# A change to a kernel

A Trainium2 kernel in raw Bass. Each change is traced through the code before it is run; then its result is given, and at the end why.

## The inputs

From the reference program:

~~~python
D_MODEL = 1024
BATCH = 1
SEQ = 512
DEPTH = 2
HEAD_DIM = 64
H_A = D_MODEL // HEAD_DIM
KV_A = 4
G_A = H_A // KV_A
WINDOW_A = 128
BLOCK_A = 128
H_B = D_MODEL // HEAD_DIM
DILATED_GROUPS = ((128, 1), (512, 4), (2048, 16))
N_GROUPS_B = len(DILATED_GROUPS)
BLOCK_B = 64
D_FF = -(-8 * D_MODEL // (3 * 256)) * 256
RMS_EPS = 1e-6
NEG = -1e30
DEPTH_2 = 1
CTX_LEN = 256
GRID_W = 64
H_M = 8
D_HM = 64
W_M = H_M * D_HM
H_R = 8
D_HR = 64
W_R = H_R * D_HR
MIX_W = W_M + W_R
W_LORA = 64
A_LORA = 64
G_LORA = 128
CONV_K = 3
CONV_CH = 2 * W_M + 3 * W_R
SECTION_WIDTHS = (W_M, W_M, W_R, W_R, W_R, W_M, W_M, 4 * H_M, W_LORA, W_LORA, A_LORA, G_LORA)
IN_COLS = sum(SECTION_WIDTHS)
SPLIT_POINTS = tuple(int(v) for v in np.cumsum(SECTION_WIDTHS)[:-1])
CHUNK = 64
N_GROUPS = 4
E_PER_GROUP = 8
N_EXPERTS = N_GROUPS * E_PER_GROUP
TOP_K_IN_GROUP = 2
D_EXPERT = 512
MOE_BLOCK = 256
ALPHA = (2.0 * DEPTH_2) ** 0.25
BETA = (8.0 * DEPTH_2) ** -0.25
DECAY_SCALE = math.exp(-0.5)
def setup_inputs(seed=0):
    out = dict(first_inputs(seed))
    for name, value in second_inputs(seed + 1).items():
        if name != "x":
            out[name + "_2"] = value
    return out
def setup_inputs(seed=0):
    import zlib
    import numpy as np
    out = dict(_drawn_inputs(seed))
    spreads = {}
    factors = {'norm_mix': 3.337,
     'sink_a': 21.344,
     'ctx_2': 3.955,
     'c_ctx_2': 3.542,
     'm_bias_i_2': 14.157,
     'm_bias_f_2': 2.698,
     'm_norm_w_2': 4.641,
     'r_kk_2': 138.409,
     'r_ka_2': 3.158,
     'r_norm_w_2': 4.119,
     'r_norm_b_2': 19.394,
     'ln2_b_2': 2.823,
     'rt_g_b_2': 19.681,
     'rt_e_b_2': 14.563}
    for name, (base, spread) in spreads.items():
        noise = np.random.default_rng([zlib.crc32(name.encode()), seed]).standard_normal(out[name].shape)
        drawn = base * np.exp(spread * noise) if base else spread * noise
        out[name] = jnp.asarray(drawn.astype(out[name].dtype))
    for name, factor in factors.items():
        out[name] = (out[name] * factor).astype(out[name].dtype)
    return out
~~~

## The kernel

This version passes the check below. Parts that the changes do not touch are left out, as marked.

~~~python
from contextlib import ExitStack
import numpy as np
import concourse.bass as bass
from concourse import mybir
F32 = mybir.dt.float32
F32R = mybir.dt.float32r
U32 = mybir.dt.uint32
ALU = mybir.AluOpType
ACT = mybir.ActivationFunctionType
AX = mybir.AxisListType
P = 128
D = 1024
# ... lines 13 to 15 left out
DH = 64
# ... lines 17 to 30 left out
class Weights:
# ... lines 32 to 34 left out
        self.at, self.split, self.whole_units = 0, 0, 0
# ... lines 36 to 61 left out
    def feed(self, sp, units, ahead=RING, first=0):
# ... lines 63 to 75 left out
        for i in range(max(first, whole * RING), last):
# ... lines 77 to 98 left out
class Normed:
    NAMES = ("h_hi_ready", "h_lo_ready", "summed", "mean_ready", "root_ready", "rstd_ready", "turned", "columns_ready")
    def __init__(self, ctx, nc, c, x, h, gain, name, columns=0, fresh=False):
        self.c, self.x, self.h, self.gain, self.columns, self.fresh = c, x, h, gain, columns, fresh
        self.squares = ctx.enter_context(nc.sbuf_tensor(f"{name}_squares", [P, 2, T], F32)) if fresh else None
# ... lines 104 to 173 left out
def ffn_stage(nc, c, w, h, x, gain, name, next_gain=None, ahead=1):
    with ExitStack() as ctx:
        def sb(n, shape, dt=F32):
            return ctx.enter_context(nc.sbuf_tensor(f"{name}_{n}", shape, dt))
# ... lines 178 to 186 left out
        bank = c.bank
        units = U_GATE_UP + U_DOWN
        with nc.Block() as block:
# ... lines 190 to 196 left out
            def _(pe):
                def gate_up(first, j, i):
                    unit = w.parts(pe, j, first + i)
                    if first + i >= 2:
                        pe.wait_ge(whole_ready, j * RING + (first + i - 1))
                    for half in range(2):
                        for k in range(DC):
                            b = (half * DC + k) * P
                            if first + i == 0 and half == 0:
# ... lines 206 to 290 left out
class ContextNorm:
# ... lines 292 to 294 left out
        self.c, self.src, self.parts, self.rows, self.scale, self.shift, self.kept = c, src, parts, rows, scale, shift, kept
# ... lines 296 to 339 left out
    def place(self, act):
        for k in range(DC):
            act.wait_ge(self.scaled, k + 1)
            act.activation(self.src[:, k, :], self.src[:, k, :], ACT.Identity, bias=self.shift(k), scale=self.scale(k)).then_inc(self.placed, 1)
            if k >= 1:
                self.high(act, k - 1)
        self.high(act, DC - 1)
# ... lines 347 to 349 left out
def out_stage(nc, c, w, o, parts, x, name, kept=None, context=None):
    BANKS = 7 if context else 8
    with ExitStack() as ctx:
# ... lines 353 to 355 left out
        bank = c.bank
        if context:
            context.use(more)
        with nc.Block() as block:
            @block.sync
            def _(sp):
# ... lines 362 to 364 left out
                if context:
                    w.feed(sp, U_OUT - 1)
                    context.store(sp)
                    w.feed(sp, U_OUT, first=U_OUT - 1)
# ... lines 369 to 376 left out
            def _(act):
# ... lines 378 to 384 left out
                for m_ in range(DC):
                    if context and m_ == 3:
                        context.root(act)
                    if context and m_ == 4:
                        context.place(act)
# ... lines 390 to 436 left out
    bank = c.bank
# ... lines 438 to 512 left out
class Modulation:
    NAMES = ("cleared", "spread_ready", "pick_ready", "rows_turned", "strips_added", "mod_ready", "mod1_ready")
    def __init__(self, ctx, nc, c, w, cond, bias, mod, mod1):
        def sb(n, shape):
            return ctx.enter_context(nc.sbuf_tensor(f"ada_{n}", shape, F32))
# ... lines 518 to 520 left out
        self.spread, self.pick, self.rows = sb("spread", [P, DC, ADA_WIDE]), sb("pick", [P, ADA_WIDE]), sb("rows", [P, self.n_out * P])
# ... lines 522 to 541 left out
        rows = self.rows[:, :].rearrange("p (m q i) -> p q m i", q=ADA_TILES, i=ADA_WIDE)
# ... lines 543 to 557 left out
class PairItem:
    def __init__(self, heads, slopes, dist, scores, values, out):
        self.heads, self.slopes, self.dist, self.scores, self.values, self.out = heads, slopes, dist, scores, values, out
        self.keys = dist.shape[-1]
def attention_stage(nc, c, w, items, name, sink, project=None, modulation=None):
# ... lines 563 to 568 left out
    with ExitStack() as ctx:
        def sb(n, shape):
            return ctx.enter_context(nc.sbuf_tensor(f"{name}_{n}", shape, F32))
# ... lines 572 to 583 left out
        per = project.chunks if project else 0
        pairs = project.pairs if project else 0
        in_pair = N // pairs if pairs else N + 1
        def S(i, half):
# ... lines 588 to 599 left out
        with nc.Block() as block:
# ... lines 601 to 618 left out
            def _(pe):
# ... lines 620 to 638 left out
                def values(i):
                    it = items[i]
                    pe.wait_ge(probT_ready, 2 * i + 2)
                    if i >= 1:
                        pe.wait_ge(out_copied, i)
                    n = it.keys // P
                    for t in range(n):
                        for half in HALVES:
                            m = pe.matmul(O[half * DH:(half + 1) * DH, 0:P], it.values[half][t], probT[:, half, t * P:(t + 1) * P],
                                          start=(t == 0), stop=(t == n - 1))
                    m.then_inc(out_done, 1)
                for j in range(per):
                    pair_chunk(0, j)
                for i in range(N + LAG + 1):
                    chunks = chunks_after(i)
                    if i < N:
# ... lines 655 to 659 left out
                        for parts in it.scores:
                            for half, (lhs, rhs, at) in enumerate(parts):
                                m = pe.matmul(S(i, half)[:, at:at + rhs.shape[-1]], lhs, rhs, start=True, stop=True)
                        m.then_inc(scores_done, 1)
                    if LAG + 1 <= i:
                        values(i - LAG - 1)
# ... lines 666 to 679 left out
            def _(dve):
# ... lines 681 to 700 left out
                for i in range(N + LAG + 1):
                    if i < N:
# ... lines 703 to 706 left out
                        for half in HALVES:
                            dve.tensor_tensor_reduce(prob[:, i % SB, half, 0:it.keys], S(i, half)[:, 0:it.keys], it.dist, -it.slopes[half],
# ... lines 709 to 711 left out
                        if sink is not None:
                            at = it.heads[0]
                            dve.tensor_tensor(sunk[:, i, :], sink[:, at:it.heads[1] + 1:it.heads[1] - at], top[:, i, :],
# ... lines 715 to 758 left out
def attention_a_items(q, k_, v, dist, o):
    items = []
    for m in range(DC):
        heads = [m // 4 * 8 + m % 4 + 4 * half for half in range(2)]
        kvs = [m // 4 * 2 + half for half in range(2)]
        rows = [slice(half * DH, (half + 1) * DH) for half in range(2)]
        for b in range(TT):
            first, last = max(0, b - 1), min(TT, b + 2)
            off = (first - b + 1) * P
            keys = (last - first) * P
            items.append(PairItem(heads, [slopes()[h] for h in heads], dist[:, off:off + keys],
                                  [[(q[r, m, b * P:(b + 1) * P], k_[r, m // 4, first * P:last * P], 0) for r in rows]],
                                  [[v[:, t, kv * DH:(kv + 1) * DH] for t in range(first, last)] for kv in kvs],
                                  o[:, m, b * P:(b + 1) * P]))
    return items
def attention_b_items(qk, v, dist, o):
    items = []
    for m in range(DC):
        heads = [2 * m, 2 * m + 1]
        rows = [slice(half * DH, (half + 1) * DH) for half in range(2)]
        cols = [slice(h * DH, (h + 1) * DH) for h in heads]
        buf = qk[m % 2]
        for r in range(TT):
            tile = slice(r * P, (r + 1) * P)
            items.append(PairItem(heads, [slopes()[h] for h in heads],
# ... lines 784 to 881 left out
NH = 8
CTX = 256
TA = CTX + T
# ... lines 885 to 915 left out
        for to, of in self.loads:
# ... lines 917 to 977 left out
SIDE = (0, 32)
# ... lines 979 to 981 left out
    def step(ins, wait=True):
# ... lines 983 to 989 left out
class Gates:
# ... lines 991 to 996 left out
        g.bm, g.rows = self.b, (self.low, self.reset, self.m)
    def use(self, semaphores):
        (self.dve_step, self.neg_ready, self.exp_ready, self.ln_ready, self.pre_ready, self.post_ready, self.turned, self.cleared) = semaphores
    def vector(self, dve):
# ... lines 1001 to 1016 left out
        for side, rev in ((slice(0, 32), False), (slice(32, GR), True)):
            if not rev:
                step(dve.tensor_tensor_scan(self.m[side, :], self.low[side, :], u.li[side, :], 0.0, ALU.add, ALU.max))
                step(dve.tensor_tensor_scan(self.b[side, :], self.reset[side, :], self.low[side, :], 0.0, ALU.mult, ALU.add))
            else:
                for lo, hi, init in ((0, CTX, 0.0), (CTX, TA, self.m[side, 0:1])):
                    def back(x):
                        return x[side, lo:hi][:, ::-1]
# ... lines 1025 to 1029 left out
        for d in range(2):
            side = slice(SIDE[d], SIDE[d] + 8)
            end = 0 if d else P - 1
            step(dve.tensor_copy(small[side, 1, :], g.bm[side, end:TA:P]))
            for before, tile in zip(ORDER[d], ORDER[d][1:]):
                at = before * P + end
                step(dve.tensor_copy(small[side, 0, tile:tile + 1], self.m[side, at:at + 1]))
# ... lines 1037 to 1056 left out
def project_in_stage(nc, c, w, h, u, pads, entry, gates, constants):
# ... lines 1058 to 1079 left out
    with nc.Block() as block:
# ... lines 1081 to 1096 left out
        def _(pe):
            entry.tensor(pe)
            for n, (kind, m) in enumerate(items):
# ... lines 1100 to 1104 left out
                first = P // 2 if kind == "lf" else 0
                wide = P // 2 if kind in ("la", "li", "lf") else P
                parts = [(lat(n), slice(CTX, TA))] + ([(con(n), slice(0, CTX))] if kind not in ("mo", "lg") else [])
                for dst, toks in parts:
                    if n == 0 and toks.start == 0:
                        pe.wait_ge(entry.loaded, 16 * len(entry.loads))
                    for k in range(DC):
                        if n == 0 and toks.start == CTX:
                            pe.wait_ge(entry.h_lo_ready, k + 1)
                        b = (q % 2 * DC + k) * P + first
# ... lines 1115 to 1236 left out
def mlstm_stage(nc, c, u, g, hsum):
    with ExitStack() as ctx:
        def sb(n, shape):
            return ctx.enter_context(nc.sbuf_tensor(f"ml_{n}", shape, F32))
        ktm, kw, expo = g.ktm, g.kw, g.expo
        sc, hout = g.sc, g.hout
        state = sb("state", [P, 2, MC, DH + 1])
# ... lines 1244 to 1255 left out
        with nc.Block() as block:
            @block.tensor
            def _(pe):
# ... lines 1259 to 1285 left out
                for n, (d, p, t) in enumerate(steps):
# ... lines 1287 to 1289 left out
                    if t >= 2:
# ... lines 1291 to 1298 left out
                        for e in range(4):
# ... lines 1300 to 1302 left out
                            for q in range(2):
                                rows = slice(q * DH, q * DH + DH)
                                mm = pe.matmul(out[q], g.qi[rows, d, e, lt:lt + P], state[rows, d, e, :], start=False, stop=True)
# ... lines 1306 to 1326 left out
            def _(dve):
                dve.memset(state[:, :, :, :], 0.0).then_inc(state_step, 1)
# ... lines 1329 to 1353 left out
                for n, (d, p, t) in enumerate(steps):
# ... lines 1355 to 1370 left out
                    if t >= 2:
                        for q in range(2):
# ... lines 1373 to 1387 left out
                            hs = hsum[:, t - 2, :].rearrange("p (m a e) -> p a m e", a=2, e=DH)[:, q, :, :]
                            dve.tensor_tensor(hs, hs, hout[:, i % 2, :, :], ALU.add).then_inc(h_added, 1)
                            dve.wait_ge(h_added, i + 1)
                    if p < TAT - 1:
                        dve.wait_ge(gain_done, n + 1)
                        dve.tensor_tensor(state[:, d, :, :], state[:, d, :, :],
                                          g.decay[:, d, :, t:t + 1].broadcast_to([P, MC, DH + 1]), ALU.mult).then_inc(state_step, 1)
                        dve.wait_ge(state_step, 2 * n + 3)
                        dve.tensor_tensor(state[:, d, :, :], state[:, d, :, :],
# ... lines 1397 to 1399 left out
def rwkv_prepare_stage(nc, c, u, r, f):
    N = 2 * MC
    RB = 2
    with ExitStack() as ctx:
        def sb(n, shape):
            return ctx.enter_context(nc.sbuf_tensor(f"rp_{n}", shape, F32))
# ... lines 1406 to 1417 left out
        heads = early[:, 2 * TA + 2 * T + MC * TA:2 * TA + 2 * T + MC * TA + MC * P].rearrange("p (m q) -> p m q", q=P)
# ... lines 1419 to 1434 left out
        with nc.Block() as block:
# ... lines 1436 to 1443 left out
            def _(pe):
# ... lines 1445 to 1466 left out
                def spread_root(m):
# ... lines 1468 to 1471 left out
                    pe.matmul(c.wide[3][:, 0:T], heads[:, m, :], rn[:, 0:T], start=True, stop=True)
                    pe.matmul(c.wide[3][:, T:TA], heads[:, m, :], rn[:, T:TA], start=True, stop=True).then_inc(spread, 1)
# ... lines 1474 to 1516 left out
            def _(act):
# ... lines 1518 to 1538 left out
                def values(t):
                    act.wait_ge(turned, t + 1)
                    act.copy(r.vtm[:, t, :], c.bank[6 + t % 2][:, :]).then_inc(v_copied, 1)
# ... lines 1542 to 1561 left out
                for i in range(N):
# ... lines 1563 to 1566 left out
                    if i in (3, 4, 5):
                        values(2 * i - 6)
                        values(2 * i - 5)
# ... lines 1570 to 1572 left out
            def _(dve):
# ... lines 1574 to 1631 left out
                dve.tensor_copy(heads.rearrange("p m (a q) -> p (m a) q", a=2), c.ident[:, 0:P:16].unsqueeze(2).broadcast_to([P, 2 * MC, DH])).then_inc(heads_ready, 1)
# ... lines 1633 to 1677 left out
def rwkv_stage(nc, c, r, f, masks, hsum, mixed, mo, room):
    with ExitStack() as ctx:
        def sb(n, shape, dt=F32):
            return ctx.enter_context(nc.sbuf_tensor(f"rw_{n}", shape, dt))
        both = range(2)
        G = [nc.alloc_sbuf_tensor_at("rw_G0", [P, 2, NH, 4 * P], F32, offset=room.ring_at), sb("G1", [P, 2, NH, 4 * P])]
        F = [nc.alloc_sbuf_tensor_at("rw_F0", [P, 2, MC, 4, P], F32, offset=room.x_at), sb("F1", [P, 2, MC, 4, P])]
        X, XT = [sb(f"X{d}", [P, 2, NH, DH]) for d in both], [sb(f"XT{d}", [P, 2, NH, DH]) for d in both]
        full = [sb(f"full{d}", [P, NH, P]) for d in both]
        Q = [sb(f"Q{d}", [P, NH, DH]) for d in both]
        tm = [sb(f"tm{d}", [P, 2, DM]) for d in both]
        base, U = [sb(f"base{d}", [P, NH, DH]) for d in both], [sb(f"U{d}", [P, NH, DH]) for d in both]
        baseT = [base[d][:, :, :].rearrange("p h e -> p (h e)").rearrange("p (m t) -> p m t", t=P) for d in both]
        S, S2 = [sb(f"S{d}", [P, MC, DH]) for d in both], [sb(f"S2{d}", [P, MC, DH]) for d in both]
        sq, st = base[0][:, :, :].rearrange("p h e -> p (h e)"), sb("st", [P, TT, 4, NH])
# ... lines 1693 to 1695 left out
        fresh = c.semaphores("rw", [f"{n}{d}" for n in names for d in both] + ["norm_step", "var_ready", "root_ready", "normed", "turned", "mixed", "masks_loaded"])
# ... lines 1697 to 1702 left out
        side = [c.bank[4:6], c.bank[6:8]]
        half = [slice(0, DH), slice(DH, P)]
# ... lines 1705 to 1707 left out
        def place(h):
            return h % 2 * 4 + h // 2
# ... lines 1710 to 1713 left out
        def source(d):
            return d
        def by_four(bank, at):
            return bank[:, at:at + 4 * DH].rearrange("p (h t) -> p h t", h=4)
        with nc.Block() as block:
            @block.sync
            def _(sp):
                for p in range(TAT):
                    for d in both:
                        if p >= 2:
                            sp.wait_ge(gain_done[d], p - 1)
                        sp.dma_start(F[d][:, p % 2, :, :, :], f.scratch[d, tile(p, d)]).then_inc(loaded[p % 2][d], 16)
# ... lines 1726 to 1729 left out
            def _(pool):
# ... lines 1731 to 1736 left out
                def diagonal(p, d, g):
# ... lines 1738 to 1740 left out
                    for b in both:
                        pool.tensor_copy(full[d][half[b], group(g), half[b]], XT[d][half[b], p % 2, group(g), :]).then_inc(diagonal_ready[d], 1)
                pool.wait_ge(masks_loaded, 16 * len(masks.loads))
                for d in both:
                    fill(0, d)
                for d in both:
                    fill(1, d)
                for p in range(TAT):
                    for d in both:
                        pool.wait_ge(filled[d], 2 * min(p + 2, TAT))
                    for g in range(2):
                        for d in both:
                            diagonal(p, d, g)
                    if p + 2 < TAT:
                        for d in both:
                            pool.wait_ge(diagonal_ready[d], 4 * (p + 1))
                        for d in both:
                            fill(p + 2, d)
            @block.tensor
            def _(pe):
                def starts(p, d):
                    pe.wait_ge(loaded[p % 2][d], 16 * (p // 2 + 1))
                    if p >= 2:
                        pe.wait_ge(s_ready[d], p)
                    elif p == 1:
                        pe.wait_ge(mixed_ready, MC)
                    for h in range(NH):
                        rows, m = half[h % 2], h // 2
                        for b in both:
                            mm = pe.matmul(side[d][h % 2][half[b], m * DH:(m + 1) * DH], F[d][rows, p % 2, m, 0, half[b]],
                                           F[d][rows, p % 2, m, 2, half[b]], start=True, stop=True)
                    mm.then_inc(au_done[d], 1)
                def pairs(p, d, m):
                    if m == 0:
                        pe.wait_ge(x_started[d], 2 * (p + 1))
                    else:
                        pe.wait_ge(pair_masked[d], p * NH + 2 * m)
                    for part in range(2):
                        for h in (2 * m, 2 * m + 1):
                            rows = half[h % 2]
                            ar = F[d][rows, p % 2, m, 0:2, :].rearrange("p a t -> p (a t)")
                            mm = pe.matmul(side[d][h % 2][:, 2 * P * part:2 * P * (part + 1)], F[d][rows, p % 2, m, 2 + part, :], ar, start=True, stop=True)
                            if part == 1:
                                mm.then_inc(pair_done[d], 1)
                def q_step(p, k, d, g):
                    n = step_no(p, k, g)
                    if k == 1:
                        pe.wait_ge(x_started[d], 2 * (p + 1))
                        pe.wait_ge(pair_masked[d], p * NH + 4 * g + 4)
                    else:
                        pe.wait_ge(x_ready[d], step_no(p, k - 1, g) + 1)
                    if n >= 1:
                        pe.wait_ge(q_ready[d], n)
                    for e in range(4):
                        h = 4 * g + e
                        dst = QB[d][:, e * DH:(e + 1) * DH]
                        if k < LAST:
                            for b in both:
                                mm = pe.matmul(dst[half[b]], G[d][half[b], p % 2, h, half[b]], X[d][half[b], p % 2, h, :], start=True, stop=True)
                        else:
                            a = source(d)
                            mm = pe.matmul(dst[half[1 - a]], G[d][half[a], p % 2, h, half[1 - a]], X[d][half[a], p % 2, h, :], start=True, stop=True)
                    mm.then_inc(q_done[d], 1)
                def xx_step(p, k, d, g):
                    n = step_no(p, k, g)
                    pe.wait_ge(q_ready[d], n + 1)
                    if k == 1:
                        pe.wait_ge(xt_started[d], 4 * p + 2 * g + 2)
                    if n >= 1:
                        pe.wait_ge(x_ready[d], n)
                    for e in range(4):
                        h = 4 * g + e
                        x, xt = XB[d][:, e * DH:(e + 1) * DH], XB[d][:, (4 + e) * DH:(5 + e) * DH]
                        if k < LAST:
                            for b in both:
                                pe.matmul(xt[half[b]], Q[d][half[b], h, :], XT[d][half[b], p % 2, h, :], start=True, stop=True)
                            for b in both:
                                mm = pe.matmul(x[half[b]], XT[d][half[b], p % 2, h, :], Q[d][half[b], h, :], start=True, stop=True)
                        else:
                            a = source(d)
                            mm = pe.matmul(xt[half[a]], Q[d][half[1 - a], h, :], XT[d][half[1 - a], p % 2, h, :], start=True, stop=True)
                    mm.then_inc(xx_done[d], 1)
                def turn(p, d):
                    pe.wait_ge(pair_masked[d], min(p + 2, TAT) * NH)
                    for a in both:
                        for m in range(MC):
                            mm = pe.transpose(side[d][a][:, m * P:(m + 1) * P], F[d][:, p % 2, m, 2 + a, :], c.ident[:, :])
                        mm.then_inc(tm_done[d], 1)
                def chain(p, d, part):
                    t = tile(p, d)
                    pairs_of_heads = [(m, [(a, half[a], slice((2 * m + a) * DH, (2 * m + a + 1) * DH)) for a in both]) for m in range(MC)]
                    if part == 0:
                        if p < TAT - 1:
                            pe.wait_ge(tm_copied[d], 2 * (p + 1))
                        else:
                            pe.wait_ge(pair_masked[d], TAT * NH)
# ... lines 1837 to 1846 stand in the diff
                        for m in range(MC):
                            mm = pe.transpose(side[d][1][:, m * P:(m + 1) * P], baseT[d][:, m, :], c.ident[:, :])
                        mm.then_inc(base_done[d], 1)
                    elif part == 2:
                        pe.wait_ge(base_ready[d], p + 1)
                        pe.wait_ge(x_ready[d], step_no(p, LAST, 1) + 1)
# ... lines 1853 to 1874 stand in the diff
                                ms = slice(m * DH, (m + 1) * DH)
                                for a, rows, hs in heads:
                                    pe.matmul(side[d][1][rows, ms], tm[d][:, 0, hs], U[d][:, place(2 * m + a), :], start=True, stop=False)
                                for a, rows, hs in heads:
                                    mm = pe.matmul(side[d][1][rows, ms], tm[d][:, 1, hs], r.vtm[:, t, hs], start=False, stop=True)
                            mm.then_inc(gain_done[d], 1)
                def turn_hidden():
                    pe.wait_ge(normed, TT)
                    for m in range(MC):
                        for t in range(TT):
                            mm = pe.transpose(side[m // 2][m % 2][:, t * P:(t + 1) * P], hsum[:, t, m * P:(m + 1) * P], c.ident[:, :])
                        mm.then_inc(turned, 1)
                for d in both:
                    starts(0, d)
                for m in range(MC):
                    for d in both:
                        pairs(0, d, m)
                for p in range(TAT):
                    for k in range(1, LEVELS):
                        for s in range(SLOTS):
                            d, g = s % 2, s // 2
                            q_step(p, k, d, g)
                            if s >= 1:
                                xx_step(p, k, (s - 1) % 2, (s - 1) // 2)
                            elif k >= 2:
                                xx_step(p, k - 1, 1, 1)
                            elif p >= 1:
                                xx_step(p - 1, LAST, 1, 1)
                            at = SLOTS * (k - 1) + s
                            if p >= 1:
                                if at in (0, 1):
                                    turn(p - 1, at)
                                elif at in (2, 3):
                                    chain(p - 1, at - 2, 0)
                                elif at in (4, 5):
                                    chain(p - 1, at - 4, 1)
                                elif at in (7, 8):
                                    chain(p - 1, at - 7, 2)
                                elif at in (10, 11):
                                    chain(p - 1, at - 10, 3)
                            elif at == 12:
                                turn_hidden()
                            if p + 1 < TAT:
                                if at in (14, 15):
                                    starts(p + 1, at - 14)
                                elif at >= 16:
                                    pairs(p + 1, at % 2, (at - 16) // 2)
                xx_step(TAT - 1, LAST, 1, 1)
                for part in range(4):
                    for d in both:
                        chain(TAT - 1, d, part)
            @block.vector
            def _(dve):
                for d in both:
                    dve.memset(S[d][:, :, :], 0.0).then_inc(s_ready[d], 1)
                    dve.memset(full[d][half[1 - source(d)], :, half[source(d)]], 0.0).then_inc(cleared[d], 1)
                def start_x(p, d):
                    dve.wait_ge(au_done[d], p + 1)
                    dve.wait_ge(filled[d], 2 * p + 2)
                    for a in both:
                        dve.copy_predicated(X[d][:, p % 2, a:NH:2, :], masks.level[:, d, 0, :].unsqueeze(1).broadcast_to([P, MC, DH]),
                                            by_four(side[d][a], 0)).then_inc(x_started[d], 1)
                def mask_pairs(p, d, m):
                    for h in (2 * m, 2 * m + 1):
                        dve.wait_ge(pair_done[d], p * NH + h + 1)
                        dve.tensor_tensor(G[d][:, p % 2, h, :].rearrange("p (a t) -> p a t", a=2), side[d][h % 2].rearrange("p (a t) -> p a t", a=2),
                                          masks.pair[:, d, :].unsqueeze(1).broadcast_to([P, 2, 2 * P]), ALU.mult).then_inc(pair_masked[d], 1)
                    if m % 2 == 1:
                        g = m // 2
                        dve.wait_ge(pair_masked[d], p * NH + 4 * g + 4)
                        for b in both:
                            dve.copy_predicated(XT[d][half[b], p % 2, group(g), :],
                                                masks.level[half[b], 1 - d, 0, :].unsqueeze(1).broadcast_to([DH, 4, DH]),
                                                G[d][half[b], p % 2, group(g), half[b]]).then_inc(xt_started[d], 1)
                def grow(p, k, d, g):
                    dve.wait_ge(xx_done[d], step_no(p, k, g) + 1)
                    if k < LAST:
                        dve.copy_predicated(X[d][:, p % 2, group(g), :], masks.level[:, d, k, :].unsqueeze(1).broadcast_to([P, 4, DH]),
                                            by_four(XB[d], 0))
                        dve.copy_predicated(XT[d][:, p % 2, group(g), :], masks.level[:, 1 - d, k, :].unsqueeze(1).broadcast_to([P, 4, DH]),
                                            by_four(XB[d], 4 * DH)).then_inc(x_ready[d], 1)
                    else:
                        a = source(d)
                        if p >= 1:
                            dve.wait_ge(u_done[d], p)
                        dve.tensor_copy(full[d][half[a], group(g), half[1 - a]], by_four(XB[d], 4 * DH)[half[a]]).then_inc(x_ready[d], 1)
                def finish(p, d):
# ... lines 1962 to 1964 left out
                    if t >= 2:
                        dve.wait_ge(y_done[d], sum(q >= 2 for q in ORDER[d][:p + 1]))
                        y, part = mixed[:, MC:, (t - 2) * P:(t - 1) * P], side[d][0].rearrange("p (m t) -> p m t", t=P)
# ... lines 1968 to 1972 left out
                    if p < TAT - 1:
                        dve.tensor_tensor(S2[d][:, :, :], S[d][:, :, :], by_four(side[d][1], 0), ALU.add).then_inc(s2_ready[d], 1)
                        dve.wait_ge(s2_ready[d], p + 1)
                        dve.tensor_tensor(S[d][:, :, :], S2[d][:, :, :], f.gain[:, d, :, t:t + 1].broadcast_to([P, MC, DH]),
# ... lines 1977 to 1993 left out
                def mix_hidden(m):
                    dve.wait_ge(turned, MC)
                    dve.scalar_tensor_tensor(out=mixed[:, m, :], in0=side[m // 2][m % 2], scalar=c.cols[:, COLS["m_norm_w"] + m:COLS["m_norm_w"] + m + 1],
                                             in1=mo[:, m, :], op0=ALU.mult, op1=ALU.mult).then_inc(mixed_ready, 1)
                dve.wait_ge(masks_loaded, 16 * len(masks.loads))
                for d in both:
                    start_x(0, d)
                for m in range(MC):
                    for d in both:
# ... lines 2003 to 2030 left out
                for d in both:
                    finish(TAT - 1, d)
            @block.scalar
            def _(act):
                def carry_q(p, k, d, g):
# ... lines 2036 to 2039 left out
                    rows = slice(0, P) if k < LAST else half[1 - source(d)]
                    act.copy(Q[d][rows, group(g), :], by_four(QB[d], 0)[rows]).then_inc(q_ready[d], 1)
                def carry_turned(p, d):
                    for a in both:
                        act.wait_ge(tm_done[d], 2 * p + a + 1)
                        act.copy(tm[d][:, a, :], side[d][a]).then_inc(tm_copied[d], 1)
                def carry(p, d, part):
                    if part == 0:
                        act.wait_ge(baseT_done[d], p + 1)
                        act.copy(baseT[d], side[d][0].rearrange("p (m t) -> p m t", t=P)).then_inc(baseT_ready[d], 1)
                    elif part == 1:
                        act.wait_ge(base_done[d], p + 1)
                        act.copy(base[d][:, :, :], side[d][1].rearrange("p (h e) -> p h e", e=DH)).then_inc(base_ready[d], 1)
                    else:
                        act.wait_ge(u_done[d], p + 1)
                        for a in both:
                            act.copy(U[d][:, group(a), :], by_four(side[d][a], 0)).then_inc(u_ready[d], 1)
# ... lines 2057 to 2074 left out
                for part in range(3):
                    for d in both:
                        carry(TAT - 1, d, part)
class HeadNorm:
# ... lines 2079 to 2081 left out
    def __init__(self, ctx, nc, c, mixed, g, bonus):
# ... lines 2083 to 2085 left out
        self.rstd = ctx.enter_context(nc.sbuf_tensor("hn_rstd", [P, T], F32))
        self.heads = ctx.enter_context(nc.sbuf_tensor("hn_heads", [P, MC, P], F32))
# ... lines 2088 to 2103 left out
    def tensor_spread(self, pe, m):
# ... lines 2105 to 2108 left out
        pe.matmul(self.c.bank[6 + m % 2], self.heads[:, m, :], self.rstd[:, :], start=True, stop=True).then_inc(self.spread, 1)
    def vector(self, dve):
# ... lines 2111 to 2114 left out
        dve.tensor_copy(self.heads.rearrange("p m (a q) -> p (m a) q", a=2),
# ... lines 2116 to 2149 left out
        self.sums, self.squares, self.tmp, self.rstd = sums, squares, tmp, rstd
# ... lines 2151 to 2186 left out
def route_stage(nc, c, w, o, x, kept, g, bonus, gate, first, second, h, consts, loads, route, tokens):
    NR = E_GROUPS + EXPERTS
    rt, rt_bias, iota, earlier, pairs = consts
    with ExitStack() as ctx:
        def sb(n, shape, dt=F32):
            return ctx.enter_context(nc.sbuf_tensor(f"rt_{n}", shape, dt))
        LT, L = sb("LT", [NR, T]), sb("L", [P, TT, NR])
        lg8, top, idx, idxf = sb("lg8", [P, TT, 8]), sb("top", [P, TT, 8]), sb("idx", [P, TT, 8], U32), sb("idxf", [P, TT, 8])
        eg, sums, group = sb("eg", [P, TT, E_GROUPS]), sb("sums", [P, TT, 8]), sb("group", [P, TT])
# ... lines 2196 to 2205 left out
        (chunk_done, grown, added, loaded, logits_done, logits_copied, logits_turned, dve_step, shifted, exp_ready, gap_ready, odds_ready,
         members_ready, ranks_done, turned, copied, tokens_stored, low_ready, named_ready, slots_done) = head.use(second.use(first.use(fresh)))
        before, total = c.bank[0][:, 0:TT * EXPERTS], c.bank[0][:, 256:256 + EXPERTS]
        logits, small, SLOTS_AT = c.bank[4][0:NR, :], c.bank[5][:, 0:TT * NR], c.bank[1][:, 0:2 * P]
        TURN = c.wide[1], c.wide[3]
        with nc.Block() as block:
# ... lines 2212 to 2224 left out
            def _(pe):
# ... lines 2226 to 2245 left out
                for m in range(DC):
                    chunk(m, MC if m < head.EARLY else 0, DC)
                    if m >= 2:
                        pe.wait_ge(added, m - 1)
                        first.sum_chunk(pe, m - 2)
                for k in range(DC - 2, DC):
                    pe.wait_ge(added, k + 1)
                    first.sum_chunk(pe, k)
                first.sum_squares(pe)
                for k in range(DC):
                    pe.wait_ge(first.placed, k + 1)
# ... lines 2257 to 2289 left out
            def _(dve):
# ... lines 2291 to 2299 left out
                first.vector(dve)
# ... lines 2301 to 2373 left out
            def _(act):
# ... lines 2375 to 2378 left out
                first.scalar(act)
# ... lines 2380 to 2393 left out
def experts_stage(nc, c, w, route, tokens, pair_rows):
    ALL = U_EXPERT * EXPERTS
    base = w.at
    with ExitStack() as ctx:
        def sb(n, shape, dt=F32):
            return ctx.enter_context(nc.sbuf_tensor(f"ex_{n}", shape, dt))
        w_hi, w_lo = [sb(f"w_hi{i}", [P, UNIT], F32R) for i in range(RING)], [sb(f"w_lo{i}", [P, UNIT], F32R) for i in range(RING)]
        rows, results = route.tokens, sb("results", [P, 2, D])
# ... lines 2402 to 2421 left out
        with nc.Block() as block:
            @block.sync
            def _(sp):
                with sp.Fori(0, rounds_of(sp)) as r:
                    with sp.Fori(0, ALL // RING - 1) as j:
                        for i in range(RING):
                            n = base + i
                            sp.wait_ge(w.used, ALL * r + RING * j + (n + 1))
                            sp.dma_start(w.ring[n % RING][:, :], w.stream[RING * j + (n + RING)]).then_inc(w.loaded[n % RING], 16)
                    for i in range(RING):
                        n = base + i
# ... lines 2433 to 2469 left out
            def _(pe):
# ... lines 2471 to 2475 left out
                def products(dst, a_hi, a_lo, b_hi, b_lo, first, last):
                    pe.matmul(dst, a_hi, b_hi, start=first, stop=False)
                    pe.matmul(dst, a_hi, b_lo, start=False, stop=False)
                    return pe.matmul(dst, a_lo, b_hi, start=False, stop=last)
                def step(e, j2, s):
                    if s < EXPERTS:
                        pe.wait_ge(x_ready, e + (s + 1))
                        for n in range(4):
                            at = gate_up_at(s, n)
                            pe.wait_ge(w.used, U_EXPERT * e + (base + at + 1))
# ... lines 2486 to 2492 left out
                    if s >= 1:
# ... lines 2494 to 2496 left out
                        for n in range(2):
                            at = down_at(s - 1, n)
                            pe.wait_ge(w.used, U_EXPERT * e + (base + at + 1))
# ... lines 2500 to 2515 left out
            def _(act):
                act.wait_ge(blank_ready, 1)
                act.activation(begun[:, 0:1], blank[:, :], ACT.Silu).then_inc(low_read, 1)
                def hi(e, at):
                    n = base + at
# ... lines 2521 to 2560 left out
            def _(dve):
                dve.memset(begun[:, 1:2], 0.0).then_inc(high_read, 1)
                def lo(e, at):
                    n = base + at
# ... lines 2565 to 2604 left out
def tail_stage(nc, c, route, pair_rows, x, gate, scale, shift, out):
    with ExitStack() as ctx:
        def sb(n, shape):
            return ctx.enter_context(nc.sbuf_tensor(f"tail_{n}", shape, F32))
        both, squares, rstd = sb("both", [P, TT, 2, D]), sb("squares", [P, 2, T]), sb("rstd", [P, T])
# ... lines 2610 to 2613 left out
        with nc.Block() as block:
            @block.sync
            def _(sp):
                for t in range(TT):
                    sp.dma_start(both[:, t, :, :].rearrange("p n d -> p (n d)"),
# ... lines 2619 to 2629 left out
            def _(dve):
                for t in range(TT):
                    dve.wait_ge(loaded[t], 16)
                    dve.tensor_scalar(both[:, t, 0, :], both[:, t, 0, :], route.share[:, t, 0:1], None, ALU.mult).then_inc(scaled, 1)
                    dve.wait_ge(scaled, t + 1)
                    dve.scalar_tensor_tensor(out=both[:, t, 0, :], in0=both[:, t, 1, :], scalar=route.share[:, t, 1:2], in1=both[:, t, 0, :],
# ... lines 2636 to 2643 left out
            def _(pe):
                for t in range(TT):
                    pe.wait_ge(summed, t + 1)
                    for k in range(DC):
                        mm = pe.transpose(c.bank[k][:, t * P:(t + 1) * P], both[:, t, 0, k * P:(k + 1) * P], c.ident[:, :])
# ... lines 2649 to 2665 left out
def second_block(nc, c, w, a, x, mod, mod1, ctx_parts, out, upto, dump):
    with ExitStack() as block_ctx:
        def sb(n, shape, dt=F32):
            return block_ctx.enter_context(nc.sbuf_tensor(n, shape, dt))
        c.same = sb("same", [P, P])
# ... lines 2671 to 2678 left out
        def at(part, which=0, plus=False):
            return lambda k: (mod1 if plus else mod)[:, part * DC + k, which:which + 1]
        with ExitStack() as mixer_ctx:
            def sm(n, shape, dt=F32):
                return mixer_ctx.enter_context(nc.sbuf_tensor(n, shape, dt))
# ... lines 2684 to 2689 left out
            def view(first, count, wide):
                return late[:, first:first + count * wide].rearrange("p (k t) -> p k t", t=wide)
            hsum, mixed = view(0, TT, DM), view(0, DC, T)
            u, r, f, g = Bag(), Bag(), Bag(), Bag()
            u.mo, r.g, r.bonus, r.vtm = sm("mo", [P, MC, T]), view(4096, MC, T), view(6144, MC, T), view(8192, TAT, DM)
            f.gain = sm("state_gain", [P, 2, MC, TAT])
            f.scratch = nc.dram_tensor("factors", [2, TAT, P, MC, 4, P], F32, kind="Internal").ap()
            with ExitStack() as in_ctx:
                def si(n, shape, dt=F32):
                    return in_ctx.enter_context(nc.sbuf_tensor(n, shape, dt))
# ... lines 2700 to 2702 left out
                with ExitStack() as m_ctx:
                    def smm(n, shape, dt=F32):
                        return m_ctx.enter_context(nc.sbuf_tensor(n, shape, dt))
# ... lines 2706 to 2710 left out
                    with ExitStack() as p_ctx:
                        def sp_(n, shape, dt=F32):
                            return p_ctx.enter_context(nc.sbuf_tensor(n, shape, dt))
# ... lines 2714 to 2757 left out
            first = Norm(c, x, x, x, col("ln1_g"), col("ln1_b"), c.bank[0], c.bank[1], squares, rstd[:, 0, :])
# ... lines 2759 to 2761 left out
            route_stage(nc, c, w, mixed, x, kept, r.g, r.bonus, at(2), first, second, h, (rt, rt_bias, iota, earlier, pairs), loads, route, tokens)
# ... lines 2763 to 2768 left out
    at = 0
# ... lines 2770 to 2776 left out
def first_block(nc, c, w, a, x, mod, mod1, ctx_parts, upto, dump):
    with ExitStack() as first:
        h = tuple(first.enter_context(nc.sbuf_tensor(n, [P, DC, T], F32R)) for n in ("h_hi", "h_lo"))
        w.hi = [first.enter_context(nc.sbuf_tensor(f"unit_hi{i}", [P, UNIT], F32R)) for i in range(2)]
        c.rstd, c.squares = (first.enter_context(nc.sbuf_tensor(n, [P, T], F32)) for n in ("rstd", "squares"))
        c.rstd_columns = first.enter_context(nc.sbuf_tensor("rstd_columns", [P, 2, TT], F32))
        with ExitStack() as layer:
            def sl(n, shape):
                return layer.enter_context(nc.sbuf_tensor(n, shape, F32))
# ... lines 2786 to 2803 left out
        with ExitStack() as layer:
            def sl(n, shape, dt=F32):
                return layer.enter_context(nc.sbuf_tensor(n, shape, dt))
# ... lines 2807 to 2820 left out
def program(nc, a, out, upto=99, dump=None):
    with ExitStack() as ctx:
        def sb(n, shape, dt=F32):
            return ctx.enter_context(nc.sbuf_tensor(n, shape, dt))
# ... lines 2825 to 2832 left out
        c.bank = [c.wide[i // 2][:, i % 2 * 512:(i % 2 + 1) * 512] for i in range(8)]
# ... lines 2834 to 2873 left out
def first_block_units(i):
    order = [m // 4 * 8 + m % 4 + 4 * half for m in range(DC) for half in range(2)]
    heads = np.concatenate([np.arange(h * DH, (h + 1) * DH) for h in order])
    qkv, out_a = i["w_qkv_a"][0], i["w_out_a"][0]
    yield by_column_chunk(np.concatenate([qkv[:, :D][:, heads], qkv[:, D:D + 2 * P]], 1))
# ... lines 2879 to 2881 left out
    yield by_column_chunk(out_a[heads, :])
# ... lines 2883 to 2886 left out
        for half in range(2):
# ... lines 2888 to 2896 left out
    at = np.cumsum([0, DM, DM, DM, DM, DM, DM, DM, 4 * NH, 64, 64, 64, P])
# ... lines 2898 to 2922 left out
def query_scales():
    heads_a = [[m // 4 * 8 + m % 4 + 4 * half for half in range(2)] for m in range(DC)]
    heads_b = [[2 * m + half for half in range(2)] for m in range(DC)]
    return [np.repeat(np.array([[DH ** -0.5 / -slopes()[h] for h in hs] for hs in heads], np.float32).T, DH, 0) for heads in (heads_a, heads_b)]
# ... lines 2927 to 2932 left out
    same = (i[:, None] // DH == i[None, :] // DH).astype(np.float32)
    before = [i[:, None] < i[None, :], i[:, None] > i[None, :]]
# ... lines 2935 to 2956 left out
    of = lambda name: i[name + "_2"][0].reshape(-1)
# ... lines 2958 to 2996 left out
~~~

## The check

Each version is built for the chip and then run in the instruction-level simulator with its race detector on. The run must end, and the outputs must be finite and agree with the reference within bounds. A version can fail by a data race, a semaphore race, a deadlock, NaN or inf, wrong values, a read of memory that it has not written, or a refusal by the build. The simulator fills memory that was never written with NaN and refuses most reads of bytes that still belong to an earlier tile. The race detector takes semaphore waits and drains, with what follows from them, as order. Queue order serves between TensorE's matmuls and transposes, except in the row-tile case below; on another engine it does not order a compute instruction's write after an earlier compute instruction's read, whatever the distance. It also counts as data races, when nothing orders them, two engines on one PSUM bank and 32-partition quadrant, reads included; two matmuls from different row tiles of one tiling mode into one bank and quadrant; and two Pool instructions in which different Q7 cores both read or both write the same 16 partitions, the cores being counted from each operand's start partition. A wait on an engine's compute instruction covers its earlier compute instructions. Most reads of SBUF or PSUM bytes last written under another tensor's name are refused, padding included.

## Change 1, to the kernel above

~~~diff
--- before.py
+++ after.py
@@ -1837,10 +1837,20 @@
                         pe.wait_ge(s_ready[d], p + 1)
                         for m, heads in pairs_of_heads:
                             ts = slice(m * P, (m + 1) * P)
-                            for a, rows, hs in heads:
-                                pe.matmul(side[d][0][rows, ts], S[d][rows, m, :], F[d][rows, p % 2, m, 0, :], start=True, stop=False)
-                            for a, rows, hs in heads:
-                                mm = pe.matmul(side[d][0][rows, ts], r.vtm[:, t, hs], G[d][:, p % 2, 2 * m + a, 2 * P:3 * P], start=False, stop=True)
+                            def state(first):
+                                for a, rows, hs in heads:
+                                    mm = pe.matmul(side[d][0][rows, ts], S[d][rows, m, :], F[d][rows, p % 2, m, 0, :], start=first, stop=not first)
+                                return mm
+                            def values(first):
+                                for a, rows, hs in heads:
+                                    mm = pe.matmul(side[d][0][rows, ts], r.vtm[:, t, hs], G[d][:, p % 2, 2 * m + a, 2 * P:3 * P], start=first, stop=not first)
+                                return mm
+                            if m % 2 == 0:
+                                state(True)
+                                values(False)
+                            else:
+                                values(True)
+                                mm = state(False)
                         mm.then_inc(baseT_done[d], 1)
                     elif part == 1:
                         pe.wait_ge(baseT_ready[d], p + 1)
@@ -1853,22 +1863,35 @@
                         pe.wait_ge(diagonal_ready[d], 4 * (p + 1))
                         if p == 0:
                             pe.wait_ge(cleared[d], 1)
+                        a = source(d)
                         for h in range(NH):
-                            mm = pe.matmul(side[d][h % 2][:, h // 2 * DH:(h // 2 + 1) * DH], full[d][:, h, :], base[d][:, h, :], start=True, stop=True)
+                            u = side[d][h % 2][:, h // 2 * DH:(h // 2 + 1) * DH]
+                            pe.matmul(u[half[1 - a]], full[d][half[1 - a], h, half[1 - a]], base[d][half[1 - a], h, :], start=True, stop=False)
+                            pe.matmul(u[half[a]], full[d][half[a], h, half[a]], base[d][half[a], h, :], start=True, stop=True)
+                            mm = pe.matmul(u[half[1 - a]], full[d][half[a], h, half[1 - a]], base[d][half[a], h, :], start=False, stop=True)
                         mm.then_inc(u_done[d], 1)
                     else:
                         pe.wait_ge(u_ready[d], 2 * p + 2)
                         if t >= 2:
                             for m, heads in pairs_of_heads:
                                 ts = slice(m * P, (m + 1) * P)
-                                for a, rows, hs in heads:
-                                    pe.matmul(side[d][0][rows, ts], S[d][rows, m, :], F[d][rows, p % 2, m, 1, :], start=True, stop=False)
-                                for a, rows, hs in heads:
-                                    pe.matmul(side[d][0][rows, ts], U[d][:, place(2 * m + a), :], G[d][:, p % 2, 2 * m + a, P:2 * P],
-                                              start=False, stop=False)
-                                for a, rows, hs in heads:
-                                    mm = pe.matmul(side[d][0][rows, ts], r.vtm[:, t, hs], G[d][:, p % 2, 2 * m + a, 3 * P:4 * P],
-                                                   start=False, stop=True)
+                                def state(first):
+                                    for a, rows, hs in heads:
+                                        mm = pe.matmul(side[d][0][rows, ts], S[d][rows, m, :], F[d][rows, p % 2, m, 1, :], start=first, stop=not first)
+                                    return mm
+                                def corrected(first):
+                                    for a, rows, hs in heads:
+                                        pe.matmul(side[d][0][rows, ts], r.vtm[:, t, hs], G[d][:, p % 2, 2 * m + a, 3 * P:4 * P], start=first, stop=False)
+                                    for a, rows, hs in heads:
+                                        mm = pe.matmul(side[d][0][rows, ts], U[d][:, place(2 * m + a), :], G[d][:, p % 2, 2 * m + a, P:2 * P],
+                                                       start=False, stop=not first)
+                                    return mm
+                                if m % 2 == 0:
+                                    state(True)
+                                    mm = corrected(False)
+                                else:
+                                    corrected(True)
+                                    mm = state(False)
                             mm.then_inc(y_done[d], 1)
                         if p < TAT - 1:
                             for m, heads in pairs_of_heads:
~~~

### Trace

1. The diff, hunk by hunk.
 - Part 0 of `chain`: the products into `side[d][0][rows, ts]` become helpers `state(first)` and `values(first)`. Even m issues state then values; odd m issues values then state. It touches `S`, `F`, `r.vtm`, `G` and `baseT_done`.
 - Part 2: the product `full[d][:, h, :]` by `base[d][:, h, :]` becomes three products on halves, into bank `side[d][h % 2]`, columns `h // 2 * DH` onward. It touches `full`, `base` and `u_done`.
 - Part 3: the y products into `side[d][0]` become `state` and `corrected`. The order of `U` and `r.vtm` swaps, and odd m starts with `corrected`. It touches `y_done`.

2. Part 0, flags. For m=0, `state(True)` gives start=True, stop=False, once for a=0 into partitions 0-63 and once for a=1 into 64-127. `values(False)` then gives start=False, stop=True. For m=1, `values(True)` starts both halves and `state(False)` adds and stops. Does a start in m=1 spoil m=0? The Trainium skill (PSUM page) says that a first matmul clears the written-bits of its bank on the quadrants it writes, not the data. The m=0 columns 0-127 are already complete when m=1 starts columns 128-255, so nothing adds to them later. Within one m, the start for a=1 covers quadrants 2 and 3, and the a=0 group is in 0 and 1. The same holds for m=2 and m=3.

3. Part 0, the returned instruction. For m=0 and m=2 `mm` is not assigned, but the loop ends on m=3, where `mm = state(False)` binds the a=1 product, the last one issued. `mm.then_inc(baseT_done[d], 1)` still fires once per (p, d), and a wait on it covers the earlier products. The helpers are called within the same iteration, so `m`, `ts` and `heads` hold the current values.

4. Part 0, row tiles. `S[d][rows, m, :]` has 64 rows: a=0 is row tile 0 writing quadrants 0 and 1, and a=1 is row tile 64 writing quadrants 2 and 3. The value products contract over 128 rows, a different tiling mode. Does the alternation bring row tile 0 and row tile 64 into one quadrant? The sequence in quadrants 0 and 1 is state(a=0), values, values(m=1), state(a=0), state(a=0) for m=2, and so on: only row tile 0 among the 64-row products. Quadrants 2 and 3 see only row tile 64. No pair crosses here.

5. Part 2, operands. With d=0, `source(0)` gives a=0. For h=0, `u` is `side[0][0][:, 0:64]`. The products are:
 - (i) `u[half[1]]` from `full[half[1], 0, half[1]]` and `base[half[1]]`, start=True, stop=False;
 - (ii) `u[half[0]]` from `full[half[0], 0, half[0]]` and `base[half[0]]`, start and stop;
 - (iii) `u[half[1]]` from `full[half[0], 0, half[1]]` and `base[half[0]]`, start=False, stop=True.
 The diagonal blocks come from Pool's `diagonal` (waited by `diagonal_ready` at 4*(p+1)). The off-diagonal block is written by `grow` at LAST (`full[d][half[a], group(g), half[1 - a]]`, waited by `x_ready`). The omitted block `full[half[1], 0, half[0]]` is the one memset to 0.0. The algebra equals the old full product, and every operand is written before its read.

6. Part 2, written-bits. The start of (ii) writes partitions 0-63 only, so it clears quadrants 0 and 1, not the bits of (i) in quadrants 2 and 3. If executed in order, (iii) adds to (i). The next head in the bank, h=2, starts at columns 64-127 after h=0 is done. The values would be right in order.

7. Part 2, row tiles. Do (i) and (iii) meet in one quadrant from different row tiles? (i) reads SBUF partitions 64-127, so its row tile is 64, and it writes partitions 64-127 of bank 4. (iii) reads partitions 0-63, so its row tile is 0, and it writes the same partitions 64-127 of the same bank 4, indeed the same elements. Both are 64-row by 64-column products, one tiling mode. The Trainium skill (PSUM page) says that different row tiles cannot access one PSUM bank at the same time and that software must synchronise them; two such writes into one bank and quadrant raise the collision error. The check likewise withholds queue order across row tiles.

8. Is there a wait between them? The loop body issues (i), (ii), (iii) with no `wait_ge`; the only increment is `mm.then_inc(u_done[d], 1)` after h=7. The waits above the loop (`base_ready`, `x_ready`, `diagonal_ready`, `cleared`) precede all of them. (ii) orders nothing, being itself on row tile 0. The pair is open for every h. It opens again between (iii) of h=0 (row tile 0, partitions 64-127) and (i) of h=2 (row tile 64, same partitions, bank 4). For d=1, a=1: (i) uses row tile 0 into partitions 0-63 of bank 6, (iii) row tile 64 into the same place. The last trip, h=7, repeats it in the second bank of each side.

9. Does the neighbouring code contain the same crossing, which would cast doubt on the rule? `starts` sends `rows = half[h % 2]` to bank `side[d][h % 2]`, so one bank sees one row tile. `pairs` does the same. In `q_step` and `xx_step` with k < LAST, half b goes to half b; at LAST the row tile changes against the output half, but `pe.wait_ge(q_ready[d], n)` and `pe.wait_ge(x_ready[d], n)` stand before it, covering the earlier products of that bank through their readers. No unguarded crossing is printed there, so the new one differs in kind.

10. Part 3. For m even, `corrected(False)` issues `r.vtm` with start=False, stop=False, then `U` with stop=True. For m odd, `r.vtm` starts, `U` adds with stop=False, `state(False)` stops. `U` is waited by `u_ready` at 2*p+2. The 64-row products keep half a to half a, and the others contract over 128 rows. `mm` ends on m=3 and `y_done` counts as before. This hunk closes.

11. Weighing. Parts 0 and 3 are reorderings of sums with correct flags and counts. Part 2 puts two 64-row tiles into the same bank and quadrants with nothing between them, from p=0 onward and on every schedule. No semaphore count changes, so no hang precedes it, and the arithmetic itself is sound. The forecast is a data race on PSUM between TensorE products of different row tiles.

Verdict before the run: it fails with a data race (chance of passing: 4 in 100).

### Result

The version failed with a data race.

~~~text
PsumBankConflict: PSUM bank conflict (core 0): PE WRITE(wide2) and the earlier PE WRITE(wide2) both use PSUM bank 4, partitions 64-95, and nothing orders them: the earlier instruction is PE instruction #9881 and engine PE is only synchronized with PE instructions through #9840. PSUM collision: two Tensor Engine matmuls from different row tiles (stationary operands at SBUF partitions 64 and 0, tiling mode 64x64) write the same PSUM bank quadrant (partitions 64-127 and 64-127) without ordering. The PE array runs different row tiles of one tiling mode concurrently; on trn2 this is NRT error 1004 (PSUM_COLLISION) at 4 or more fp32 columns per matmul and silently wrong sums at 1-2 columns.
Prior Instruction I-15643 :  PE Matmult wait:S[rw_cleared0]>=1 out=[dt.float32@wide2_set+65536:[[1024, 64], [1, 64]]] in=[dt.float32@rw_base0_set+32768:[[512, 64], [1, 64]], dt.float32@rw_full0_set+65600:[[1024, 64], [1, 64]]] start_tensor_calc=True stop_tensor_calc=False tile_size=(64, 64) tile_position=(64, 64) 
Current Instruction I-15645 :  PE Matmult out=[dt.float32@wide2_set+65536:[[1024, 64], [1, 64]]] in=[dt.float32@rw_base0_set:[[512, 64], [1, 64]], dt.float32@rw_full0_set+64:[[1024, 64], [1, 64]]] start_tensor_calc=False stop_tensor_calc=True tile_size=(64, 64) tile_position=(0, 64) 
~~~

## Trying a fix

Steps 7 and 8 found this: I-15643, product (i), is row tile 64 and I-15645, product (iii), row tile 0, both in bank 4, partitions 64-127. PE is synchronized only through #9840, before #9881. One 128-row product must replace (i) and (iii) for every head and side.

~~~diff
--- before.py
+++ after.py
@@ -1867,7 +1867,6 @@
                         for h in range(NH):
                             u = side[d][h % 2][:, h // 2 * DH:(h // 2 + 1) * DH]
-                            pe.matmul(u[half[1 - a]], full[d][half[1 - a], h, half[1 - a]], base[d][half[1 - a], h, :], start=True, stop=False)
                             pe.matmul(u[half[a]], full[d][half[a], h, half[a]], base[d][half[a], h, :], start=True, stop=True)
-                            mm = pe.matmul(u[half[1 - a]], full[d][half[a], h, half[1 - a]], base[d][half[a], h, :], start=False, stop=True)
+                            mm = pe.matmul(u[half[1 - a]], full[d][:, h, half[1 - a]], base[d][:, h, :], start=True, stop=True)
                         mm.then_inc(u_done[d], 1)
                     else:
~~~

The only 64-row product left in part 2 writes half[a] from half[a], so each quadrant sees one row tile there, as in part 0. The other output half contracts over 128 rows and adds its diagonal and off-diagonal blocks at once; the zero block stays skipped. u_done still counts once. The remaining risk is a fault hidden in the reordered part 3, or a crossing with products in left-out lines; both look small. Chance of passing: 91 in 100.

The patched version passed the check.

The run confirms that part 2 passes beside the reordered parts 0 and 3; no run tested those hunks alone, and the patched version was not run on a chip. It cures the fault and still skips the zero block, giving up only the split of the `half[1 - a]` output. "One 128-row product must replace (i) and (iii)" is too strong: a wait that covers the earlier product, there and again between two heads of one bank, would also order them.

## Why change 1 failed

The deciding rule is in the Trainium skill's PSUM page and in the stated check: TensorE queue order does not serve between different row tiles of one tiling mode that write one bank and quadrant. Before the change, the contraction of `full[d][:, h, :]` with `base[d][:, h, :]` over all 128 rows protected these lines. A chip would be harmed: the skill page measured error 1004 at four or more fp32 columns per matmul, and these products have 64.

The trace in hindsight. The forecast was right, and steps 7 and 8 decided it. Step 9's remark that the waits in `q_step` and `xx_step` cover the earlier products rests on left-out definitions of `step_no`, `QB` and `XB`. The pass of the patched version supports steps 2, 3, 4 and 10 in the simulator, since the `state`, `values` and `corrected` hunks remain in it. The later crossing between h=0 and h=2, which step 8 found, is not named by the message; the patched version removes it too.

To carry over. When a change splits a full-height TensorE contraction into 64-row or 32-row parts, check for each output quadrant which SBUF start partition each product reads: an accumulation or neighbouring write from another row tile of the same tiling mode into the same bank and quadrant needs a wait or an explicit drain between them.
